# A change to a kernel

A Trainium2 kernel in Tile. Each change is traced through the code before it is run; then its result is given, and at the end why.

## The inputs

From the reference program:

~~~python
D_MODEL = 1024
BATCH = 1
SEQ = 128
DEPTH = 1
DEC_BATCH = 1
DEC_SEQ = 512
PAST_LEN = 256
GRID_W = 64
HEAD_DIM = 64
MIX_A = D_MODEL // 2
MIX_B = D_MODEL // 4
MIX_C = D_MODEL - MIX_A - MIX_B
N_HEADS_A = MIX_A // (2 * HEAD_DIM)
KEY_DIM_B = HEAD_DIM
VAL_DIM_B = HEAD_DIM
N_HEADS_B = MIX_B // VAL_DIM_B
N_HEADS_C = MIX_C // HEAD_DIM
N_KV_C = N_HEADS_C // 2
GQA_GROUP = N_HEADS_C // N_KV_C
D_FF = 4 * D_MODEL
Q_BLOCK = 128
CHUNK = 64
ROPE_THETA = 10000.0
ROPE_AXIS_PAIRS = HEAD_DIM // 4
ALPHA = (2 * DEPTH) ** 0.25
BETA = (8 * DEPTH) ** -0.25
LN_EPS = 1e-6
RMS_EPS = 1e-6
F_MIN = 1e-6
PROJ_SIZES = (MIX_A, MIX_A, MIX_A,
              N_HEADS_B * KEY_DIM_B, N_HEADS_B * KEY_DIM_B,
              N_HEADS_B * KEY_DIM_B,
              N_HEADS_B * VAL_DIM_B, N_HEADS_B * VAL_DIM_B,
              MIX_C, N_KV_C * HEAD_DIM, N_KV_C * HEAD_DIM)
N_IN = sum(PROJ_SIZES)
kernel_name = 'hybrid_diffusion_diffattn_hgrn2_gqa_step'
~~~

The reference program's inputs, by name, type and shape:

~~~text
x_prompt: float32 [1, 128, 1024]
x_sample: float32 [1, 512, 1024]
cache_a_k: float32 [1, 1, 256, 4, 2, 64]
cache_a_v: float32 [1, 1, 256, 4, 128]
cache_c_k: float32 [1, 1, 256, 2, 64]
cache_c_v: float32 [1, 1, 256, 2, 64]
state_b_fwd: float32 [1, 1, 4, 64, 64]
state_b_bwd: float32 [1, 1, 4, 64, 64]
c: float32 [1, 1024]
c_ctx: float32 [1024]
w_ada: float32 [1, 1024, 6144]
b_ada: float32 [1, 6144]
w_in: float32 [1, 1024, 3328]
w_out: float32 [1, 1024, 1024]
lam_q1: float32 [1, 64]
lam_k1: float32 [1, 64]
lam_q2: float32 [1, 64]
lam_k2: float32 [1, 64]
subln_g: float32 [1, 128]
lb_logits_fwd: float32 [1, 256]
lb_logits_bwd: float32 [1, 256]
gnorm_g: float32 [1, 64]
qnorm_g: float32 [1, 64]
knorm_g: float32 [1, 64]
ln1_g: float32 [1, 1024]
ln1_b: float32 [1, 1024]
ln2_g: float32 [1, 1024]
ln2_b: float32 [1, 1024]
w_ff1: float32 [1, 1024, 4096]
w_ff2: float32 [1, 4096, 1024]
~~~

## The kernel

This version passes the check below. Parts that the changes do not touch are left out, as marked.

~~~python
import itertools
import math
from contextlib import ExitStack
import numpy as np
import concourse.bass as bass
import concourse.tile as tile
from concourse import mybir
from concourse._compat import with_exitstack
F32 = mybir.dt.float32
F32R = mybir.dt.float32r
U8 = mybir.dt.uint8
AF = mybir.ActivationFunctionType
# ... lines 13 to 15 left out
P = 128
D = 1024
NK = D // P
NTOK = 640
NT = NTOK // P
NLAT = 512
NPAST = 256
NKEY = NLAT + NPAST
NKC = NKEY // P
HD = 64
# ... lines 26 to 29 left out
HALF = NTOK // 2
ALPHA = 2.0 ** 0.25
LAM_INIT = 0.8 - 0.6 * math.exp(0.0)
# ... lines 33 to 39 left out
GMAX = 3 * P
NWS = 5
NWR = 2
COL_QA, COL_KA, COL_VA = 0, 512, 1024
COL_QB, COL_FF, COL_FB, COL_IB = 1536, 1792, 2048, 2304
COL_C = 2816
def f32(ap):
    return ap.bitcast(F32)
@with_exitstack
# ... lines 49 to 72 stand in the diff
    G.memset(one, 1.0)
    xh = ctile("xh", [P, NK, NTOK], F32R)
    xl = ctile("xl", [P, NK, NTOK], F32R)
    def split(hi, lo, src):
        A.copy(hi, src)
        V.tensor_tensor(lo, src, f32(hi), op=ALU.subtract)
    def wslots(name, src, cols, kper, row0=0, nslot=None, queue=None):
        n = sum(w for _, w in cols)
        nslot = nslot or NK // kper
        out = []
        for s in range(nslot):
            raw = wp.tile([P, kper * n], F32, tag="wr", name=f"{name}_r{s}", bufs=NWR)
            lo = wp.tile([P, kper * n], F32R, tag="wl", name=f"{name}_l{s}", bufs=NWS)
            hi = wp.tile([P, kper * n], F32R, tag="wh", name=f"{name}_h{s}", bufs=NWS)
            lv = lo.rearrange("p (k n) -> p k n", n=n)
            rv = raw.rearrange("p (k n) -> p k n", n=n)
            off = 0
            r0 = row0 + s * kper * P
            for c0, w in cols:
                (queue or nc.sync).dma_start(
                    rv[:, :, off : off + w],
                    src[r0 : r0 + kper * P, c0 : c0 + w].rearrange("(k p) n -> p k n", p=P),
                )
                off += w
            split(hi, lo, raw)
            hv = hi.rearrange("p (k n) -> p k n", n=n)
            for k in range(kper):
                out.append((hv[:, k, :], lv[:, k, :]))
        return out
    def mm3(ps, s, m, start, stop):
        PE.matmul(ps, s[0], m[0], start=start, stop=False)
        PE.matmul(ps, s[0], m[1], start=False, stop=False)
        PE.matmul(ps, s[1], m[0], start=False, stop=stop)
    def xcols(k, c0, n):
        return (xh[:, k, c0 : c0 + n], xl[:, k, c0 : c0 + n])
    cs = ctile("cs", [P, NK, P], F32R)
    def ada_rows(pool_ps, r, name, parts, c0s):
        n = 2 * P
        off = 0
        for c0, w in c0s:
            nc.gpsimd.dma_start(r[4:5, off : off + w], T["b_ada"][:, c0 : c0 + w])
            off += w
        ps = pool_ps(name)
        for k in range(NK):
            PE.matmul(ps[:, :n], cs[:, k, :], parts[k][0], start=(k == 0), stop=False)
            PE.matmul(ps[:, :n], cs[:, k, :], parts[k][1], start=False, stop=(k == NK - 1))
        A.copy(r[0:4, :], ps[0:4, :n])
        return r
    masks = ctile("masks", [P, 6, P], U8)
    sc1 = ctile("sc1", [P, NK, 2])
# ... lines 123 to 129 stand in the diff
    mixed = mixed_pool.tile([P, NK, NTOK], F32, tag="mixed", name="mixed")
    ib = mixed[:, 0:2, :].rearrange("p a (b c) -> p (a b c)", c=P).rearrange("p (t v) -> p t v", v=256)
    gb = mixed[:, 2:4, :].rearrange("p a (b c) -> p (a b c)", c=P).rearrange("p (t v) -> p t v", v=256)
    ob = mixed[:, 6:8, :].rearrange("p a (b c) -> p (a b c)", c=P).rearrange("p (t v) -> p t v", v=256)
# ... lines 134 to 161 stand in the diff
                    nc.sync.dma_start(
                        raw[:, :, i, :],
                        T["w_ada"][s * 512 : (s + 1) * 512, c0 : c0 + P].rearrange("(k p) n -> p k n", p=P),
# ... lines 165 to 184 stand in the diff
                for k in range(4):
                    parts.append((hi[:, k].rearrange("p a b -> p (a b)"), lo[:, k].rearrange("p a b -> p (a b)")))
            r = ada_rows(lambda nm: pp.tile([P, 512], F32, tag="ada", name=f"psada_{nm}"),
                         sp.tile([5, 2 * P], F32, tag="adar", name=f"adar{j}", bufs=2),
# ... lines 189 to 204 stand in the diff
        for t in range(NT):
            A.copy(ib[:, t, :], acc[t][:, 0:256])
            V.tensor_copy(gb[:, t, :], acc[t][:, 256:512])
    p1 = big.enter_context(tc.tile_pool(name="p1", bufs=1, reuse_waits="tile"))
    pps = big.enter_context(tc.tile_pool(name="p1ps", bufs=2, space=PSUM, reuse_waits="tile"))
    def ps_mm(name):
        return pps.tile([P, 512], F32, tag="mm", name=name, bufs=2)
    def ps_o(name):
        return pps.tile([P, 512], F32, tag="o", name=name, bufs=2)
    def ps_s(name):
        return pps.tile([P, 1024], F32, tag="s", name=name, bufs=2)
    def p1t(tag, shape, dtype=F32, bufs=1, name=None):
        return p1.tile(shape, dtype, tag=tag, name=name or tag, bufs=bufs)
# ... lines 218 to 230 left out
    for i, nm in enumerate(("lam_q1", "lam_k1", "lam_q2", "lam_k2")):
# ... lines 232 to 236 left out
    A.activation(lam[:, 0:2], lam[:, 0:2], AF.Exp)
    V.tensor_tensor(lam[:, 2:3], lam[:, 0:1], lam[:, 1:2], op=ALU.subtract)
    V.tensor_scalar_add(lam[:, 2:3], lam[:, 2:3], LAM_INIT)
    A.activation(lam[:, 3:4], lam[:, 2:3], AF.Abs)
    V.tensor_scalar_max(lam[:, 3:4], lam[:, 3:4], 1.0)
    V.reciprocal(lam[:, 4:5], lam[:, 3:4])
    V.tensor_tensor(lam[:, 5:6], lam[:, 2:3], lam[:, 4:5], op=ALU.mult)
    V.tensor_scalar(lam[:, 5:6], lam[:, 5:6], -1.0, None, op0=ALU.mult)
    V.tensor_tensor(lam[:, 6:7], lam[:, 4:5], lam[:, 4:5], op=ALU.mult)
    V.tensor_scalar(lam[:, 6:7], lam[:, 6:7], EPS, LN_FLOOR, op0=ALU.mult, op1=ALU.max)
# ... lines 247 to 257 stand in the diff
    V.tensor_tensor(lbt[:, 3, :], lbt[:, 2, :], lbt[:, 2, :], op=ALU.subtract)
    V.tensor_scalar(lbt[:, 4, :], lbt[:, 3, :], -1.0, 1.0, op0=ALU.mult, op1=ALU.add)
    def halves(ps):
        return ps.rearrange("p (a b) -> p a b", a=2)[:, :, 0:HALF]
    def hv(t):
        return t.rearrange("p (a b) -> p a b", a=2)
    def fm_gemm(ps, wk, c0):
        for k in range(NK):
            h, l = wk[k][0][:, c0 : c0 + P], wk[k][1][:, c0 : c0 + P]
            for st, mv, first, last in ((h, xh, True, False), (h, xl, False, False), (l, xh, False, True)):
                for a in range(2):
                    PE.matmul(ps[:, a * 512 : a * 512 + HALF], st, mv[:, k, a * HALF : (a + 1) * HALF],
                              start=first and k == 0, stop=last and k == NK - 1)
    def sigmoid_(t):
        A.activation(t, t, AF.Exp, scale=-1.0)
        A.activation(t, t, AF.Ln, bias=one)
# ... lines 274 to 280 stand in the diff
        sigmoid_(x)
        V.tensor_scalar(x, x, lbt[:, 4, h : h + 1], lbt[:, 3, h : h + 1], op0=ALU.mult, op1=ALU.add)
        V.tensor_scalar_max(x, x, F_MIN)
        V.tensor_scalar(k, x, -1.0, 1.0, op0=ALU.mult, op1=ALU.add)
        A.activation(x, x, AF.Ln)
        V.tensor_tensor_scan(b[0:HD], scanm[0:HD], x[0:HD], 0.0, op0=ALU.mult, op1=ALU.add)
        V.tensor_tensor_scan(b[HD:P, ::-1], scanm[HD:P], x[HD:P, ::-1], 0.0, op0=ALU.mult, op1=ALU.add)
        bk[h], bb[h] = k, b
    def fb_chunk(i):
# ... lines 290 to 292 left out
        wk = wslots(f"wfb{i}", T["w_in"], cols, 4)
# ... lines 294 to 298 left out
    def qb_chunk():
        wk = wslots("wqb", T["w_in"], ((COL_QB, 256),), 4)
        for j in range(2):
# ... lines 302 to 307 left out
            bq.append(q)
    lq, lk = {}, {}
    for i, L in enumerate(LEVELS):
        lqk = p1t(("u0", "u1", "u2", "u10")[i], [P, 2, GMAX], name=f"b_lqk{L}")
        G.memset(lqk, 0.0)
        lq[L], lk[L] = lqk[:, 0, :], lqk[:, 1, :]
    def mrep(i, n):
# ... lines 315 to 326 stand in the diff
        nc.gpsimd.dma_start(st[0:HD, 1, :], T["state_b_fwd"][h])
        nc.gpsimd.dma_start(st[HD:P, NT - 1, :], T["state_b_bwd"][h])
        bc = b.rearrange("p (c t) -> p c t", t=P)
        A.activation(dec[0:HD], bc[0:HD, :, P - 1], AF.Exp)
        A.activation(dec[HD:P], bc[HD:P, :, 0], AF.Exp)
        A.activation(qhat, b, AF.Exp)
        V.tensor_tensor(qhat, qhat, q, op=ALU.mult)
        khts = []
        for c0, ncg in GROUPS:
            n = ncg * P
            t0 = c0 * P
# ... lines 338 to 344 stand in the diff
                                bc[r, c0 : c0 + ncg, e : e + 1].to_broadcast([HD, ncg, P]), op=ALU.subtract)
            A.activation(kh[:, 0:n], kh[:, 0:n], AF.Exp, scale=-1.0)
            V.tensor_tensor(kh[:, 0:n], kh[:, 0:n], kv, op=ALU.mult)
            pt = ps_o(f"pskht{h}{c0}")
            for c in range(ncg):
                PE.transpose(pt[:, c * P : (c + 1) * P], kh[:, c * P : (c + 1) * P], ident)
            kht = p1t("b_kht", [P, GMAX], bufs=2, name=f"b_kht{h}{c0}")
            A.copy(kht[:, 0:n], pt[:, 0:n])
            khts.append(kht)
            def level_mm(dst, kt, qt, rows_=slice(0, P)):
# ... lines 355 to 401 left out
        for (c0, ncg), kht in zip(GROUPS, khts):
# ... lines 403 to 414 left out
        po = ps_o(f"psob{h}")
# ... lines 416 to 421 left out
    def b_final():
# ... lines 423 to 430 left out
        A.activation(ss, ss, AF.Ln, scale=1.0 / HD, bias=eps)
        A.activation(ss, ss, AF.Exp, scale=-0.5)
        V.tensor_tensor(o4, o4, ss.rearrange("p (g o) -> p g o", o=1).to_broadcast([P, NT * NHB, HD]), op=ALU.mult)
        V.tensor_tensor(o4, o4, gng.rearrange("p (o v) -> p o v", o=1).to_broadcast([P, NT * NHB, HD]), op=ALU.mult)
        V.tensor_scalar_max(sq, g1, X_FLOOR)
        sigmoid_(sq)
        V.tensor_tensor(sq, sq, g1, op=ALU.mult)
        V.tensor_tensor(o1, o1, sq, op=ALU.mult)
        for i in range(2):
            pt = ps_s(f"psbt{i}")
# ... lines 441 to 472 stand in the diff
        g.kl = p1t("a_kl", [P, NKEY], F32R, name=f"kl{g.name}")
        for lo, n, srcs in ((0, NLAT, [z[:, g.kcol : g.kcol + P] for z in g.z[1:]]),
                            (NLAT, NPAST, [g.ck[:, 0, :], g.ck[:, 1, :]])):
            pk = ps_o(f"psk{g.name}{lo}")
            for i, s in enumerate(srcs):
                PE.transpose(pk[:, i * P : (i + 1) * P], s, ident)
            for m in range(2):
                r = slice(m * HD, (m + 1) * HD)
                for r2 in (slice(0, HD), slice(HD, P)):
                    A.copy(g.kd[m][r2, lo : lo + n], pk[r, 0:n])
                V.tensor_tensor(g.kl[r, lo : lo + n], pk[r, 0:n], f32(g.kd[m][r, lo : lo + n]), op=ALU.subtract)
    def queries(g, pairs):
        g.q = {}
        for j, (col, ms) in enumerate(pairs):
# ... lines 487 to 489 left out
            for hf, (tag, m) in enumerate(ms):
                qt = p1t(("a_q0", "a_q1", "b_k0", "b_k1")[tag], [P, NLAT], F32R, name=f"q{g.name}{tag}")
                src = pq[hf * HD : (hf + 1) * HD, :]
# ... lines 493 to 505 left out
    def softmax_map(g, tag, t, sm, col, name):
        qt, m = g.q[tag]
        ps = ps_s(f"pss{name}")
        qs = slice((t - 1) * P, t * P)
        r = slice(m * HD, (m + 1) * HD)
        for lo, n in ((0, 512), (512, 256)):
            PE.matmul(ps[:, lo : lo + n], qt[:, qs], g.kd[m][:, lo : lo + n], start=True, stop=False)
            PE.matmul(ps[:, lo : lo + n], qt[r, qs], g.kl[r, lo : lo + n], start=False, stop=True)
        nm = p1t("a_nm", [P, 1], bufs=4, name=f"nm{name}")
        V.tensor_reduce(nm, ps[:, 0:NKEY], axis=AX.X, op=ALU.max, negate=True)
        pr = p1t(f"u{next(p_count) % 3}", [P, NKEY], name=f"p{name}")
# ... lines 517 to 528 stand in the diff
            mm3(po, (g.vh[:, c, :], g.vl[:, c, :]), (h, l), c == 0, c == NKC - 1)
    pt_count = itertools.count()
    p_count = itertools.count()
    def pt_tiles(name):
        i = next(pt_count) % 2
        return [[p1t(f"u{4 + 4 * i + 2 * j + s}", [P, 3, 256], F32R, name=f"t{j}{s}{name}") for s in range(2)]
                for j in range(2)]
    def a_gemm(h):
        g = new_grp(f"A{h}", T["cache_a_k"][:, h * P : (h + 1) * P], T["cache_a_v"][:, h * P : (h + 1) * P])
        g.kcol = P
        wk = wslots(f"wa{h}", T["w_in"], [(c + h * P, P) for c in (COL_QA, COL_KA, COL_VA)], 2)
        for t in range(NT):
            ps = ps_mm(f"psA{h}{t}")
# ... lines 542 to 557 stand in the diff
        A.activation(sq[:, 0:n], po, AF.Square)
        pm = ps_o(f"psms{h}{c0}")
        PE.matmul(pm[:, 0:n], onesn, sq[:, 0:n], start=True, stop=True)
        A.activation(sq[:, 0:n], pm[:, 0:n], AF.Ln, bias=epsA)
        A.activation(sq[:, 0:n], sq[:, 0:n], AF.Exp, scale=-0.5)
        V.scalar_tensor_tensor(mixed[:, h, c0 : c0 + n], po, subc, sq[:, 0:n], op0=ALU.mult, op1=ALU.mult)
    def a_ctx(g, h):
        ps = ps_s(f"pscs{h}").rearrange("p (m k) -> p m k", m=2)
        for m in range(2):
            r = slice(m * HD, (m + 1) * HD)
            PE.matmul(ps[:, m, 0:P], g.cqk[r, 0, :], g.cqk[r, 2, :], start=True, stop=True)
        nm = p1t("a_cnm", [P, 2], bufs=2, name=f"cnm{h}")
        sm = p1t("a_csm", [P, 2], bufs=2, name=f"csm{h}")
        V.tensor_reduce(nm, ps[:, :, 0:P], axis=AX.X, op=ALU.max, negate=True)
        pr = p1t("b_b0", [P, 512], name=f"cp{h}")
# ... lines 573 to 575 left out
        V.reciprocal(sm, sm)
        V.tensor_tensor(sm, sm, cvec, op=ALU.mult)
        V.tensor_scalar(pr[:, P : 2 * P], pr[:, P : 2 * P], sm[:, 1:2], None, op0=ALU.mult)
        V.scalar_tensor_tensor(pr[:, 0:P], pr[:, 0:P], sm[:, 0:1], pr[:, P : 2 * P], op0=ALU.mult, op1=ALU.add)
        pt = ps_o(f"psct{h}")
        PE.transpose(pt[:, 0:P], pr[:, 0:P], ident)
        A.copy(pr[:, 2 * P : 3 * P], pt[:, 0:P])
        po = ps_o(f"psco{h}")
        PE.matmul(po[:, 0:P], g.z[0][:, 2 * P : 3 * P], pr[:, 2 * P : 3 * P], start=True, stop=True)
        a_norm(po[:, 0:P], P, h, 0)
# ... lines 586 to 608 stand in the diff
        wk = wslots("wc", T["w_in"], ((COL_C, 512),), 2)
        for t in range(NT):
            ps = ps_mm(f"psC{t}")
            for k in range(NK):
                mm3(ps, xcols(k, t * P, P), wk[k], k == 0, k == NK - 1)
            sq = p1t("tmp", [P, GMAX], bufs=3, name=f"csq{t}")
            ss = p1t("c_ss", [P, 6], bufs=2, name=f"css{t}")
            A.activation(sq, ps[:, 0:384], AF.Square)
            V.tensor_reduce(ss, sq.rearrange("p (g v) -> p g v", v=HD), axis=AX.X, op=ALU.add)
# ... lines 618 to 627 stand in the diff
                            ss.rearrange("p (g o) -> p g o", o=1).to_broadcast([P, 6, HD]), op=ALU.mult)
            for lo, n, gg in ((0, 4, qng), (256, 2, kng)):
                zz = zn[:, lo : lo + n * HD].rearrange("p (g v) -> p g v", v=HD)
                V.tensor_tensor(zz, zz, gg.rearrange("p (o v) -> p o v", o=1).to_broadcast([P, n, HD]), op=ALU.mult)
            if t == 0:
                A.copy(z[:, 384:512], ps[:, 384:512])
# ... lines 634 to 643 stand in the diff
        for j in range(4):
            n = j // 2
            r = slice(n * HD, (n + 1) * HD)
            PE.matmul(ps[:, n, (j % 2) * P : (j % 2 + 1) * P], g.cqs[j][r, :], g.cqk[r, 2, :], start=True, stop=True)
        nm = p1t("c_cnm", [P, 4])
        sm = p1t("c_csm", [P, 4])
        V.tensor_reduce(nm.rearrange("p (n m) -> p n m", n=2), ps[:, :, 0:256].rearrange("p n (m k) -> p n m k", m=2), axis=AX.X, op=ALU.max, negate=True)
        pr = p1t("b_b0", [P, 512], name="cpC")
        for j in range(4):
            A.activation(pr[:, j * P : (j + 1) * P], ps[:, j // 2, (j % 2) * P : (j % 2 + 1) * P], AF.Exp, bias=nm[:, j : j + 1],
                         accum_out=sm[:, j : j + 1])
        V.reciprocal(sm, sm)
        pv = pr.rearrange("p (m k) -> p m k", m=4)
        V.tensor_tensor(pv, pv, sm.rearrange("p (m o) -> p m o", o=1).to_broadcast([P, 4, P]), op=ALU.mult)
        pt = ps_o("pscct")
        for j in range(4):
            PE.transpose(pt[:, j * P : (j + 1) * P], pr[:, j * P : (j + 1) * P], ident)
        A.copy(pr, pt)
        po = ps_o("pscco")
        PE.matmul(po, g.z[0][:, 384:512], pr, start=True, stop=True)
        for j in range(4):
# ... lines 665 to 671 stand in the diff
        pc = ps_o("pscC")
        for i, c in enumerate((0, P, 256)):
            PE.transpose(pc[:, i * P : (i + 1) * P], g.z[0][:, c : c + P], ident)
        A.copy(g.cqk[:, 2, :], pc[:, 256:384])
        A.mul(g.cqk[0:HD, 0, :], pc[0:HD, 0:P], QSCALE)
        A.mul(g.cqk[0:HD, 1, :], pc[HD:P, 0:P], QSCALE)
        A.mul(cq[HD:P, 0, :], pc[0:HD, P : 2 * P], QSCALE)
        A.mul(cq[HD:P, 1, :], pc[HD:P, P : 2 * P], QSCALE)
        g.cqs = [g.cqk[:, 0, :], g.cqk[:, 1, :], cq[:, 0, :], cq[:, 1, :]]
# ... lines 681 to 707 stand in the diff
        if add_one:
            V.tensor_scalar_add(dst[:, k0 : k0 + 2, :], pv, 1.0)
        else:
            V.tensor_copy(dst[:, k0 : k0 + 2, :], pv)
    def ada_r(c0, getps, r):
        wk = wslots(f"wad{c0}", T["w_ada"], ((c0, 256),), 4)
        return ada_rows(lambda nm: getps(f"psada{nm}"), r, f"c{c0}", wk, ((c0, 256),))
    def ada_bcast(r, p0, dst, off, getps, name):
        pm = getps(f"psab{name}{off}")
        for v in range(2):
            PE.matmul(pm[:, v * 256 : (v + 1) * 256], sel[p0 : p0 + 5, v * P : (v + 1) * P], r, start=True, stop=True)
        for v in range(2):
            A.copy(dst[v][:, off : off + 256], pm[:, v * 256 : (v + 1) * 256])
# ... lines 721 to 723 left out
    fb_chunk(1)
    b_head(1)
    ga = [a_gemm(0)]
# ... lines 727 to 735 stand in the diff
                ada_cols(3 * D + i * 256, sh2, 2 * i, False)
        if h == 2:
# ... lines 738 to 751 stand in the diff
            split(xh[:, k, lo : lo + n], xl[:, k, lo : lo + n], mixed[:, k, lo : lo + n])
    big.close()
    xnp = ctx.enter_context(tc.tile_pool(name="xnp", bufs=1, reuse_waits="tile"))
    xn = xnp.tile([P, NT, D], F32, tag="xn", name="xn")
    for t in range(NT):
        nc.gpsimd.dma_start(xn[:, t, :], T["x_prompt"] if t == 0 else T["x_sample"][(t - 1) * P : t * P, :])
# ... lines 758 to 763 left out
    rowp = ctx.enter_context(tc.tile_pool(name="rowp", bufs=1, reuse_waits="tile"))
# ... lines 765 to 770 left out
    def small(tag, shape, name, bufs=2):
        return rowp.tile(shape, F32, tag=tag, name=name, bufs=bufs)
    def residual(t, n, ps, grow, alpha):
        sl = slice(n * 512, (n + 1) * 512)
        g = grow[1 if t == 0 else 0]
        tmp = small("t2k", [P, 512], f"rt{alpha}{t}{n}", 3)
        V.tensor_tensor(tmp, ps, g, op=ALU.mult)
        if alpha is None:
# ... lines 779 to 793 stand in the diff
            pt = ps_f(f"psh{t}{q}")
            for k in range(4):
                kk = q * 4 + k
                PE.transpose(pt[:, k * P : (k + 1) * P], xn[:, t, kk * P : (kk + 1) * P], ident)
# ... lines 798 to 805 stand in the diff
    torder = (0, 1, 2, 3, 4)
    for n in range(2):
        g1r = gate_rows(g1rows, "g1", n)
        wk = wslots(f"wo{n}", T["w_out"], ((n * 512, 512),), 2)
        for t in torder:
            ps = ps_f(f"pswo{n}{t}")
# ... lines 812 to 819 stand in the diff
        for q in range(2):
            r = htile(f"{nm}{q}")[:, 0:512]
            nc.gpsimd.dma_start(r, T[nm][:, q * 512 : (q + 1) * 512].to_broadcast([P, 512]))
            out.append(r)
        return out
    l1 = [row_halves("ln1_g"), row_halves("ln1_b")]
    for q in range(2):
        for i in range(2):
            A.mul(l1[i][q], l1[i][q], ALPHA)
    hid = []
    def ff1_unit(i, a, wk, j):
        ps = ps_f(f"psf{i}{a}")
        for k in range(NK):
            h, l = wk[k][0][:, j * P : (j + 1) * P], wk[k][1][:, j * P : (j + 1) * P]
            sl = slice(a * HALF, (a + 1) * HALF)
# ... lines 835 to 840 left out
    for c in range(NF // 2):
        wk = wslots(f"wf{c}", T["w_ff1"], ((c * 256, 256),), 4)
# ... lines 843 to 852 left out
        if 2 <= c < 2 + NT:
            t = c - 2
            for q in range(2):
                sl = slice(q * 512, (q + 1) * 512)
# ... lines 857 to 861 left out
    for n in range(2):
# ... lines 863 to 865 left out
        for s in range(NF // 2):
            wk = wslots(f"wg{n}_{s}", T["w_ff2"], ((n * 512, 512),), 2, row0=s * 256, nslot=1)
            for j in range(2):
# ... lines 869 to 872 left out
                if i < last:
                    for t in range(NT):
                        ts_ = slice(t * P, (t + 1) * P)
                        mm3(acc[t], (hh[:, ts_], hl[:, ts_]), wk[j], i == 0, False)
        g2r = gate_rows(g1rows, "g2", n)
        if n == 1:
            l2 = [row_halves("ln2_g"), row_halves("ln2_b")]
        for t in range(NT):
            ts_ = slice(t * P, (t + 1) * P)
# ... lines 882 to 893 stand in the diff
    "x_prompt": (128, 1024), "x_sample": (512, 1024),
    "cache_a_k": (256, 512), "cache_a_v": (256, 512), "cache_c_k": (256, 128), "cache_c_v": (256, 128),
    "state_b_fwd": (4, 64, 64), "state_b_bwd": (4, 64, 64), "c": (8, 128), "c_ctx": (8, 128),
    "w_ada": (1024, 6144), "b_ada": (1, 6144), "w_in": (1024, 3328), "w_out": (1024, 1024),
    "lam_q1": (1, 64), "lam_k1": (1, 64), "lam_q2": (1, 64), "lam_k2": (1, 64), "subln_g": (1, 128),
    "lb_logits_fwd": (4, 64), "lb_logits_bwd": (4, 64), "gnorm_g": (1, 64), "qnorm_g": (1, 64),
# ... lines 900 to 908 left out
def _constants():
# ... lines 910 to 924 left out
    masks = np.stack(m, axis=1).astype(f).reshape(P, 6 * P)
    scanm = np.ones((P, NTOK), f)
    scanm[:, ::P] = 0.0
    sel = np.zeros((5, 2, P), f)
    sel[[0, 2, 4], 0] = 1.0
    sel[[1, 3, 4], 1] = 1.0
    return {"k_ident": np.eye(P, dtype=f), "k_rope_c": lay(cd), "k_rope_s": lay(sd), "k_masks": masks,
            "k_scanm": scanm, "k_sel": sel.reshape(5, 2 * P)}
def kernel(**inputs):
# ... lines 934 to 937 left out
    def add(name, a):
# ... lines 939 to 947 left out
    for name, shape, _ in _OUTS:
# ... lines 949 to 953 left out
~~~

## The check

Each version is built for the chip and then run in the instruction-level simulator with its race detector on. The run must end, and the outputs must be finite and agree with the reference within bounds. A version can fail by a data race, a semaphore race, a deadlock, NaN or inf, wrong values, a read of memory that it has not written, or a refusal by the build. The simulator fills memory that was never written with NaN and refuses most reads of bytes that still belong to an earlier tile. Tile gives a tile its slot at its first write; tiles of one tag take their slots in the order in which the code first writes them, while other ready work may be reordered; a deadlock over slots is found when the kernel is built.

## Change 1, to the kernel above

~~~diff
--- before.py
+++ after.py
@@ -49,24 +49,14 @@
 def hybrid_layer_kernel(ctx: ExitStack, tc: tile.TileContext, T):
     nc = tc.nc
     V, A, G, PE = nc.vector, nc.scalar, nc.gpsimd, nc.tensor
+    A.preload_act_table_set("natural_log_exp_and_others")
     const = ctx.enter_context(tc.tile_pool(name="const", bufs=1))
     wp = ctx.enter_context(tc.tile_pool(name="wp", bufs=NWS))
     def ctile(name, shape, dtype=F32):
         return const.tile(shape, dtype, tag=name, name=name)
     ident = ctile("ident", [P, P])
-    rows = ctile("rowsin", [37, P])
     sel = ctile("sel", [P, 2 * P])
     g1rows = ctile("g1rows", [P, 2 * P])
-    nc.sync.dma_start(rows[0:8, :], T["c"])
-    nc.sync.dma_start(rows[8:16, :], T["c_ctx"])
-    nc.sync.dma_start(ident, T["k_ident"])
-    nc.gpsimd.dma_start(rows[16:24, :], T["ln1_g8"])
-    nc.gpsimd.dma_start(rows[24:32, :], T["ln1_b8"])
-    nc.gpsimd.dma_start(rows[32:33, :], T["subln_g"])
-    nc.gpsimd.dma_start(rows[33:37, 0:HD], T["lb_logits_fwd"])
-    nc.gpsimd.dma_start(rows[33:37, HD:P], T["lb_logits_bwd"])
-    for i in range(4):
-        nc.gpsimd.dma_start(sel[32 * i : 32 * i + 5, :], T["k_sel"])
     eps = ctile("eps", [P, 1])
     one = ctile("one", [P, 1])
     G.memset(eps, EPS)
@@ -123,7 +113,7 @@
     sh1 = ctile("sh1", [P, NK, 2])
     sc2 = ctile("sc2", [P, NK, 2])
     sh2 = ctile("sh2", [P, NK, 2])
-    colc = ctile("colc", [P, 37])
+    colc = ctile("colc", [P, 21])
     selc = sel[0:5].rearrange("p (v m) -> p v m", v=2)[:, :, 0]
     big = ctx.enter_context(ExitStack())
     mixed_pool = big.enter_context(tc.tile_pool(name="mixp", bufs=1))
@@ -134,28 +124,31 @@
     with ExitStack() as sctx:
         sp = sctx.enter_context(tc.tile_pool(name="startsb", bufs=1, reuse_waits="tile"))
         pp = sctx.enter_context(tc.tile_pool(name="startps", bufs=1, space=PSUM, reuse_waits="tile"))
+        crow = sp.tile([16, P], F32, tag="crow", name="crow")
+        rows = sp.tile([21, P], F32, tag="rows", name="rows")
+        nc.sync.dma_start(crow[0:8, :], T["c"])
+        nc.scalar.dma_start(crow[8:16, :], T["c_ctx"])
+        nc.scalar.dma_start(ident, T["k_ident"])
+        for i in range(4):
+            nc.gpsimd.dma_start(sel[32 * i : 32 * i + 5, :], T["k_sel"])
+        zc = sp.tile([P, NK * P], F32, tag="zc", name="zc")
+        G.memset(zc, 0.0)
         ps0 = pp.tile([P, 512], F32, tag="misc", name="ps_rows")
-        PE.transpose(ps0[:, 0:37], rows, ident[0:37, 0:37])
-        V.tensor_copy(colc, ps0[:, 0:37])
+        PE.transpose(ps0[:, 0:16], crow, ident[0:16, 0:16])
         sil = sp.tile([P, 16], F32, tag="sil", name="sil")
         sg = sp.tile([P, 16], F32, tag="sg", name="sg")
-        A.activation(sg, colc[:, 0:16], AF.Exp, scale=-1.0)
+        A.activation(sg, ps0[:, 0:16], AF.Exp, scale=-1.0)
         V.tensor_scalar_add(sg, sg, 1.0)
         V.reciprocal(sg, sg)
-        V.tensor_tensor(sil, colc[:, 0:16], sg, op=ALU.mult)
-        zc = sp.tile([P, NK * P], F32, tag="zc", name="zc")
-        G.memset(zc, 0.0)
-        A.copy(cs.rearrange("p a b -> p (a b)"), zc)
+        V.tensor_tensor(sil, ps0[:, 0:16], sg, op=ALU.mult)
+        V.tensor_copy(cs.rearrange("p a b -> p (a b)"), zc)
         silv = sil.rearrange("p (v k) -> p k v", v=2)
         V.tensor_copy(cs[:, :, 0:2], silv)
         V.tensor_tensor(cs[:, :, 2:4], silv, f32(cs[:, :, 0:2]), op=ALU.subtract)
-        mf = sp.tile([P, 6 * P], F32, tag="mf", name="mf")
-        nc.gpsimd.dma_start(mf, T["k_masks"])
-        G.tensor_copy(masks.rearrange("p a b -> p (a b)"), mf)
         def ada_load(j):
             parts = []
             for s in range(2):
-                raw = sp.tile([P, 4, 2, P], F32, tag="adar0", name=f"adaw{j}_{s}", bufs=4)
+                raw = sp.tile([P, 4, 2, P], F32, tag="adar0", name=f"adaw{j}_{s}", bufs=8)
                 lo = sp.tile([P, 4, 2, P], F32R, tag="adal", name=f"adal{j}_{s}", bufs=4)
                 hi = sp.tile([P, 4, 2, P], F32R, tag="adah", name=f"adah{j}_{s}", bufs=4)
                 for i, c0 in enumerate((D + j * P, j * P)):
@@ -165,20 +158,39 @@
                     )
                 parts.append((hi, lo, raw))
             return parts
-        xt = []
-        ada_next = ada_load(0)
-        for t in range(NT):
-            x_t = sp.tile([P, D], F32, tag=f"x{t}", name=f"x{t}")
-            nc.sync.dma_start(x_t, T["x_prompt"] if t == 0 else T["x_sample"][(t - 1) * P : t * P, :])
-            xt.append(x_t)
-        wgi = None
+        def x_load(j):
+            x_j = sp.tile([P, NT, P], F32, tag="x", name=f"x{j}", bufs=4)
+            csl = slice(j * P, (j + 1) * P)
+            nc.sync.dma_start(x_j[:, 0, :], T["x_prompt"][:, csl])
+            nc.sync.dma_start(x_j[:, 1:NT, :], T["x_sample"][:, csl].rearrange("(t p) n -> p t n", p=P))
+            return x_j
+        ahead = 3
+        ada_q, x_q = [], []
+        for j in range(ahead):
+            ada_q.append(ada_load(j))
+            x_q.append(x_load(j))
         acc = [pp.tile([P, 512], F32, tag=f"acc{t}", name=f"acc{t}") for t in range(NT)]
+        w01 = []
         for j in range(NK):
-            ada = ada_next
-            if j == 0:
-                w01 = wslots("wib", T["w_in"], ((COL_IB, 512),), 2)
-            if j + 1 < NK:
-                ada_next = ada_load(j + 1)
+            ada, x_j = ada_q[j], x_q[j]
+            if j % 2 == 0:
+                w01 += wslots(f"wib{j}", T["w_in"], ((COL_IB, 512),), 2, row0=j * P, nslot=1)
+            if j + ahead < NK:
+                ada_q.append(ada_load(j + ahead))
+                x_q.append(x_load(j + ahead))
+            if j == 2:
+                nc.gpsimd.dma_start(rows[0:8, :], T["ln1_g8"])
+                nc.gpsimd.dma_start(rows[8:16, :], T["ln1_b8"])
+                nc.gpsimd.dma_start(rows[16:17, :], T["subln_g"])
+                nc.gpsimd.dma_start(rows[17:21, 0:HD], T["lb_logits_fwd"])
+                nc.gpsimd.dma_start(rows[17:21, HD:P], T["lb_logits_bwd"])
+                mf = sp.tile([P, 6 * P], F32, tag="mf", name="mf")
+                nc.gpsimd.dma_start(mf, T["k_masks"])
+                G.tensor_copy(masks.rearrange("p a b -> p (a b)"), mf)
+            if j == 6:
+                ps1 = pp.tile([P, 512], F32, tag="misc", name="ps_rows1")
+                PE.transpose(ps1[:, 0:21], rows, ident[0:21, 0:21])
+                V.tensor_copy(colc, ps1[:, 0:21])
             parts = []
             for hi, lo, raw in ada:
                 split(hi, lo, raw)
@@ -189,16 +201,16 @@
                          f"s{j}", parts, ((D + j * P, P), (j * P, P)))
             px = pp.tile([P, 512], F32, tag="xt", name=f"psx{j}")
             for t in range(1, NT):
-                PE.transpose(px[:, (t - 1) * P : t * P], xt[t][:, j * P : (j + 1) * P], ident)
+                PE.transpose(px[:, (t - 1) * P : t * P], x_j[:, t, :], ident)
             pm = pp.tile([P, 512], F32, tag="misc", name=f"psm{j}")
-            PE.transpose(pm[:, 0:P], xt[0][:, j * P : (j + 1) * P], ident)
+            PE.transpose(pm[:, 0:P], x_j[:, 0, :], ident)
             PE.matmul(pm[:, P : P + 2], r[:, 0:P], selc, start=True, stop=True)
             PE.matmul(pm[:, P + 2 : P + 4], r[:, P : 2 * P], selc, start=True, stop=True)
             V.tensor_scalar_add(sc1[:, j, :], pm[:, P : P + 2], 1.0)
             V.tensor_copy(sh1[:, j, :], pm[:, P + 2 : P + 4])
             xm = sp.tile([P, NTOK], F32, tag="xm", name=f"xm{j}", bufs=2)
-            V.tensor_scalar(xm[:, 0:P], pm[:, 0:P], sc1[:, j, 1:2], sh1[:, j, 1:2], op0=ALU.mult, op1=ALU.add)
-            V.tensor_scalar(xm[:, P:NTOK], px, sc1[:, j, 0:1], sh1[:, j, 0:1], op0=ALU.mult, op1=ALU.add)
+            A.activation(xm[:, 0:P], pm[:, 0:P], AF.Identity, scale=sc1[:, j, 1:2], bias=sh1[:, j, 1:2])
+            A.activation(xm[:, P:NTOK], px, AF.Identity, scale=sc1[:, j, 0:1], bias=sh1[:, j, 0:1])
             split(xh[:, j, :], xl[:, j, :], xm)
             for t in range(NT):
                 mm3(acc[t], xcols(j, t * P, P), w01[j], j == 0, j == NK - 1)
@@ -247,11 +259,11 @@
     cvec = lam[:, 4:6]
     epsA = lam[:, 6:7]
     subc = p1t("subc", [P, 1])
-    V.tensor_scalar(subc, colc[:, 32:33], 1.0 - LAM_INIT, None, op0=ALU.mult)
+    V.tensor_scalar(subc, colc[:, 16:17], 1.0 - LAM_INIT, None, op0=ALU.mult)
     onesn = p1t("onesn", [P, P])
     G.memset(onesn, 1.0 / P)
     lbt = p1t("lbt", [P, 5, NHB])
-    V.tensor_tensor(lbt[:, 0, :], colc[:, 33:37], colc[:, 33:37], op=ALU.subtract)
+    V.tensor_tensor(lbt[:, 0, :], colc[:, 17:21], colc[:, 17:21], op=ALU.subtract)
     A.activation(lbt[:, 0, :], lbt[:, 0, :], AF.Exp)
     V.reciprocal(lbt[:, 1, :], lbt[:, 0, :])
     V.tensor_tensor(lbt[:, 2, :], lbt[:, 0, :], lbt[:, 1, :], op=ALU.mult)
@@ -274,7 +286,7 @@
         A.activation(t, t, AF.Exp, scale=-1.0)
     bk, bb = {}, {}
     def gates(h, ps):
-        x = p1t("b_xs", [P, NTOK], name=f"b_xs{h}")
+        x = p1t(("b_xs", "a_vh")[h % 2], [P, NTOK], name=f"b_xs{h}")
         k = p1t(f"b_k{h % 2}", [P, NTOK], name=f"b_k{h}")
         b = p1t(f"b_b{h % 2}", [P, NTOK], name=f"b_b{h}")
         V.tensor_scalar_max(hv(x), halves(ps), X_FLOOR)
@@ -315,12 +327,12 @@
         return masks[:, i : i + 1, :].to_broadcast([P, n, P])
     def b_head(h):
         k, b = bk[h], bb[h]
-        q = p1t("u6", [P, NTOK], name=f"b_q2{h}")
+        q = p1t(("u6", "a_kd0")[h % 2], [P, NTOK], name=f"b_q2{h}")
         src = bq[h // 2][(h % 2) * HD : (h % 2 + 1) * HD, :]
         A.copy(q[0:HD], src)
         A.copy(q[HD:P], src)
-        att = p1t("u7", [P, NTOK], name=f"b_att{h}")
-        qhat = p1t("u8", [P, NTOK], name=f"b_qh{h}")
+        att = p1t(("u7", "a_kd1")[h % 2], [P, NTOK], name=f"b_att{h}")
+        qhat = p1t(("u8", "a_kl")[h % 2], [P, NTOK], name=f"b_qh{h}")
         dec = p1t("b_dec", [P, NT], bufs=2, name=f"b_dec{h}")
         st = p1t("b_st", [P, NT, HD], name=f"b_st{h}")
         stn = p1t("b_stn", [P, HD], bufs=2, name=f"b_stn{h}")
@@ -338,7 +350,7 @@
             sl = slice(t0, t0 + n)
             av = att[:, sl].rearrange("p (c t) -> p c t", t=P)
             qv, kv, bv = q[:, sl], k[:, sl], b[:, sl]
-            kq = p1t("u9", [P, 2, GMAX], name=f"b_kq{h}{c0}")
+            kq = p1t(("u9", "a_vl")[h % 2], [P, 2, GMAX], name=f"b_kq{h}{c0}")
             kh, q8 = kq[:, 0, :], kq[:, 1, :]
             for r, e in ((slice(0, HD), P - 1), (slice(HD, P), 0)):
                 V.tensor_tensor(kh[r, 0:n].rearrange("p (c t) -> p c t", t=P), bc[r, c0 : c0 + ncg, :],
@@ -441,32 +453,34 @@
             for t in range(NT):
                 PE.transpose(pt[:, t * P : (t + 1) * P], ob[:, t, i * P : (i + 1) * P], ident)
             A.copy(mixed[:, 4 + i, :], pt[:, 0:NTOK])
-    def rope(dst, src, t, nh, name):
+    def rope(dst, src, tmp, t, nh):
         def br(tab):
             return tab[:, t : t + 1, :].to_broadcast([P, nh, HD])
-        tmp = p1t("tmp", [P, GMAX], bufs=3, name=f"a_rt{name}")
-        tv = tmp[:, 0 : nh * HD]
         V.tensor_tensor(dst.rearrange("p (h d) -> p h d", d=HD), src.rearrange("p (h d) -> p h d", d=HD),
                         br(rope_c), op=ALU.mult)
-        V.tensor_tensor(tv.rearrange("p (h i two) -> p h i two", h=nh, two=2),
+        V.tensor_tensor(tmp.rearrange("p (h i two) -> p h i two", h=nh, two=2),
                         src.rearrange("p (h i two) -> p h i two", h=nh, two=2)[:, :, :, ::-1],
                         rope_s[:, t : t + 1, :].rearrange("p o (i two) -> p o i two", two=2).to_broadcast([P, nh, 32, 2]),
                         op=ALU.mult)
-        V.tensor_tensor(dst, dst, tv, op=ALU.add)
+        V.tensor_tensor(dst, dst, tmp, op=ALU.add)
     class Grp:
         pass
     def new_grp(name, ck, cv):
         g = Grp()
         g.name = name
-        g.ck = p1t("b_kht", [P, 2, P], bufs=2, name=f"ck{name}")
-        g.cv = p1t("b_kht", [P, 2, P], bufs=2, name=f"cv{name}")
-        nc.gpsimd.dma_start(g.ck, ck.rearrange("(c p) n -> p c n", p=P))
-        nc.gpsimd.dma_start(g.cv, cv.rearrange("(c p) n -> p c n", p=P))
-        g.vh = p1t("a_vh", [P, NKC, P], F32R, name=f"vh{name}")
-        g.vl = p1t("a_vl", [P, NKC, P], F32R, name=f"vl{name}")
+        g.src = (ck, cv)
         g.z = []
         return g
-    def v_cache(g):
+    def cache(g):
+        g.ck = p1t("b_kht", [P, 2, P], bufs=2, name=f"ck{g.name}")
+        g.cv = p1t("b_kht", [P, 2, P], bufs=2, name=f"cv{g.name}")
+        for dst, src in zip((g.ck, g.cv), g.src):
+            nc.gpsimd.dma_start(dst, src.rearrange("(c p) n -> p c n", p=P))
+    def values(g):
+        g.vh = p1t("a_vh", [P, NKC, P], F32R, name=f"vh{g.name}")
+        g.vl = p1t("a_vl", [P, NKC, P], F32R, name=f"vl{g.name}")
+        for t in range(4):
+            split(g.vh[:, t, :], g.vl[:, t, :], g.z[1 + t][:, g.vcol : g.vcol + P])
         split(g.vh[:, 4:6, :], g.vl[:, 4:6, :], g.cv)
     def keys(g):
         g.kd = [p1t(f"a_kd{m}", [P, NKEY], F32R, name=f"kd{m}{g.name}") for m in range(2)]
@@ -517,12 +531,12 @@
         A.activation(pr, ps[:, 0:NKEY], AF.Exp, bias=nm, accum_out=sm[:, col : col + 1])
         return pr
     def transpose_p(pr, th, tl, i, name):
-        pt = ps_s(f"pst{name}")
-        for c in range(NKC):
-            PE.transpose(pt[:, c * P : (c + 1) * P], pr[:, c * P : (c + 1) * P], ident)
-        pv = pt[:, 0:NKEY].rearrange("p (c t) -> p c t", t=P)
         for s in range(2):
-            split(th[s][:, :, i * P : (i + 1) * P], tl[s][:, :, i * P : (i + 1) * P], pv[:, 3 * s : 3 * s + 3, :])
+            pt = ps_o(f"pst{name}{s}")
+            for c in range(3):
+                PE.transpose(pt[:, c * P : (c + 1) * P], pr[:, (3 * s + c) * P : (3 * s + c + 1) * P], ident)
+            split(th[s][:, :, i * P : (i + 1) * P], tl[s][:, :, i * P : (i + 1) * P],
+                  pt[:, 0:384].rearrange("p (c t) -> p c t", t=P))
     def av(po, g, th, tl):
         for c in range(NKC):
             h, l = th[c // 3][:, c % 3, :], tl[c // 3][:, c % 3, :]
@@ -542,16 +556,16 @@
             for k in range(NK):
                 mm3(ps[:, 0:384], xcols(k, t * P, P), wk[k], k == 0, k == NK - 1)
             if t == 0:
-                z = p1t("a_zc", [P, 512], name=f"zA{h}{t}")
+                z = p1t("a_zc", [P, 512], bufs=2, name=f"zA{h}{t}")
                 A.copy(z[:, 0:384], ps[:, 0:384])
                 nc.gpsimd.dma_start(T["new_a_k"][:, h * P : (h + 1) * P], z[:, P : 2 * P])
                 nc.gpsimd.dma_start(T["new_a_v"][:, h * P : (h + 1) * P], z[:, 2 * P : 3 * P])
             else:
-                z = p1t("a_z", [P, 384], bufs=4, name=f"zA{h}{t}")
-                rope(z[:, 0:256], ps[:, 0:256], t - 1, 4, f"A{h}{t}")
-                split(g.vh[:, t - 1, :], g.vl[:, t - 1, :], ps[:, 256:384])
+                z = p1t("a_z", [P, 512], bufs=4, name=f"zA{h}{t}")
+                rope(z[:, 0:256], ps[:, 0:256], z[:, 256:512], t - 1, 4)
+                A.copy(z[:, 256:384], ps[:, 256:384])
             g.z.append(z)
-        v_cache(g)
+        g.vcol = 256
         return g
     def a_norm(po, n, h, c0):
         sq = p1t("b_b1", [P, 256], name=f"sq{h}{c0}")
@@ -586,23 +600,43 @@
     def a_attn(g, h):
         queries(g, [(0, ((2 * (h % 2), 0), (2 * (h % 2) + 1, 1)))])
         keys(g)
+        values(g)
         ctx_qk(g, (0,), P)
         a_ctx(g, h)
+        units = []
         for pr_i in range(2):
-            th, tl = pt_tiles(f"A{h}{pr_i}")
             for i in range(2):
-                t = 1 + 2 * pr_i + i
-                nm = f"A{h}{t}"
-                sm = p1t("a_sm", [P, 2], bufs=3, name=f"sm{nm}")
-                pr = [softmax_map(g, 2 * (h % 2) + m, t, sm, m, f"{nm}{m}") for m in range(2)]
-                V.reciprocal(sm, sm)
-                V.tensor_tensor(sm, sm, cvec, op=ALU.mult)
-                A.mul(pr[1], pr[1], sm[:, 1:2])
-                V.scalar_tensor_tensor(pr[0], pr[0], sm[:, 0:1], pr[1], op0=ALU.mult, op1=ALU.add)
-                transpose_p(pr[0], th, tl, i, nm)
+                units.append(a_unit(g, h, pr_i, i))
+        pipeline(units)
+    def a_unit(g, h, pr_i, i):
+        t = 1 + 2 * pr_i + i
+        nm = f"A{h}{t}"
+        def s1():
+            sm = p1t("a_sm", [P, 2], bufs=3, name=f"sm{nm}")
+            pr = [softmax_map(g, 2 * (h % 2) + m, t, sm, m, f"{nm}{m}") for m in range(2)]
+            V.reciprocal(sm, sm)
+            V.tensor_tensor(sm, sm, cvec, op=ALU.mult)
+            A.mul(pr[1], pr[1], sm[:, 1:2])
+            V.scalar_tensor_tensor(pr[0], pr[0], sm[:, 0:1], pr[1], op0=ALU.mult, op1=ALU.add)
+            return pr[0]
+        def s3(th, tl):
             po = ps_o(f"psav{h}{pr_i}")
             av(po[:, 0:256], g, th, tl)
             a_norm(po[:, 0:256], 256, h, P + pr_i * 256)
+        return s1, s3, i, nm
+    def pipeline(units):
+        prs, pts, tail = {}, {}, []
+        for n in range(len(units) + 2):
+            if n < len(units):
+                prs[n] = units[n][0]()
+            m = n - 1
+            if 0 <= m < len(units):
+                _, _, i, nm = units[m]
+                pts[m] = pt_tiles(nm) if i == 0 else pts[m - 1]
+                transpose_p(prs[m], pts[m][0], pts[m][1], i, nm)
+            m = n - 2
+            if 0 <= m < len(units) and units[m][2] == 1:
+                units[m][1](*pts[m])
     def c_gemm():
         g = new_grp("C", T["cache_c_k"], T["cache_c_v"])
         g.kcol = 256
@@ -618,10 +652,10 @@
             A.activation(ss, ss, AF.Ln, scale=1.0 / HD, bias=eps)
             A.activation(ss, ss, AF.Exp, scale=-0.5)
             if t == 0:
-                z = p1t("a_zc", [P, 512], name="zC0")
+                z = p1t("a_zc", [P, 512], bufs=2, name="zC0")
                 zn = z[:, 0:384]
             else:
-                z = p1t("a_z", [P, 384], bufs=4, name=f"zC{t}")
+                z = p1t("a_z", [P, 512], bufs=4, name=f"zC{t}")
                 zt = p1t("tmp", [P, GMAX], bufs=3, name=f"zn{t}")
                 zn = zt[:, 0:384]
             V.tensor_tensor(zn.rearrange("p (g v) -> p g v", v=HD), ps[:, 0:384].rearrange("p (g v) -> p g v", v=HD),
@@ -634,10 +668,11 @@
                 nc.gpsimd.dma_start(T["new_c_k"], z[:, 256:384])
                 nc.gpsimd.dma_start(T["new_c_v"], z[:, 384:512])
             else:
-                rope(z, zn, t - 1, 6, f"C{t}")
-                split(g.vh[:, t - 1, :], g.vl[:, t - 1, :], ps[:, 384:512])
+                rt = p1t("tmp", [P, GMAX], bufs=3, name=f"rt{t}")
+                rope(z[:, 0:384], zn, rt, t - 1, 6)
+                A.copy(z[:, 384:512], ps[:, 384:512])
             g.z.append(z)
-        v_cache(g)
+        g.vcol = 384
         return g
     def c_ctx(g):
         ps = ps_s("psccs").rearrange("p (n k) -> p n k", n=2)
@@ -665,7 +700,7 @@
             c_out(po[:, j * P : (j + 1) * P], j, 0, P)
     def c_out(po, j, c0, n):
         src = po[(j // 2) * HD : (j // 2 + 1) * HD, :]
-        V.tensor_copy(mixed[(j % 2) * HD : (j % 2 + 1) * HD, 6 + j // 2, c0 : c0 + n], src)
+        A.copy(mixed[(j % 2) * HD : (j % 2 + 1) * HD, 6 + j // 2, c0 : c0 + n], src)
     def c_ctx_qk(g):
         cqk = p1t("b_xs", [P, 5, P], name="cqkC")
         g.cqk, cq = cqk[:, 0:3, :], cqk[:, 3:5, :]
@@ -681,27 +716,30 @@
     def c_attn(g):
         queries(g, [(0, ((0, 0), (1, 0))), (P, ((2, 1), (3, 1)))])
         keys(g)
+        values(g)
         c_ctx_qk(g)
         c_ctx(g)
-        for pr_i in range(2):
-            for j in range(4):
-                th, tl = pt_tiles(f"C{pr_i}{j}")
-                for i in range(2):
-                    t = 1 + 2 * pr_i + i
-                    nm = f"C{t}{j}"
-                    sm = p1t("c_sm", [P, 1], bufs=3, name=f"sm{nm}")
-                    pr = softmax_map(g, j, t, sm, 0, nm)
-                    V.reciprocal(sm, sm)
-                    V.tensor_scalar(pr, pr, sm, None, op0=ALU.mult)
-                    transpose_p(pr, th, tl, i, nm)
-                po = ps_o(f"psavC{pr_i}{j}")
-                av(po[:, 0:256], g, th, tl)
-                c_out(po[:, 0:256], j, P + pr_i * 256, 256)
+        pipeline([c_unit(g, pr_i, j, i) for pr_i in range(2) for j in range(4) for i in range(2)])
+    def c_unit(g, pr_i, j, i):
+        t = 1 + 2 * pr_i + i
+        nm = f"C{t}{j}"
+        def s1():
+            sm = p1t("c_sm", [P, 1], bufs=3, name=f"sm{nm}")
+            pr = softmax_map(g, j, t, sm, 0, nm)
+            V.reciprocal(sm, sm)
+            A.mul(pr, pr, sm)
+            return pr
+        def s3(th, tl):
+            po = ps_o(f"psavC{pr_i}{j}")
+            av(po[:, 0:256], g, th, tl)
+            c_out(po[:, 0:256], j, P + pr_i * 256, 256)
+        return s1, s3, i, nm
     def ada_cols(c0, dst, k0, add_one):
         wk = wslots(f"wad{c0}", T["w_ada"], ((c0, 256),), 4)
         r = const.tile([5, 2 * P], F32, tag="adar", name=f"adar{c0}")
-        ada_rows(lambda nm: ps_mm(f"psada{nm}"), r, f"c{c0}", wk, ((c0, 256),))
-        pm = ps_o(f"psac{c0}")
+        pm = ps_mm(f"psada{c0}")
+        ada_rows(lambda nm: pm, r, f"c{c0}", wk, ((c0, 256),))
+        pm = pm[:, 256:260]
         for i in range(2):
             PE.matmul(pm[:, 2 * i : 2 * i + 2], r[:, i * P : (i + 1) * P], selc, start=True, stop=True)
         pv = pm[:, 0:4].rearrange("p (a b) -> p a b", b=2)
@@ -727,9 +765,11 @@
     b_head(2)
     b_head(3)
     b_final()
+    cache(ga[0])
     a_attn(ga[0], 0)
     for h in range(1, NHA):
         ga.append(a_gemm(h))
+        cache(ga[h])
         a_attn(ga[h], h)
         if h == 1:
             for i in range(4):
@@ -738,14 +778,15 @@
             for i in range(4):
                 ada_cols(4 * D + i * 256, sc2, 2 * i, True)
     gc = c_gemm()
+    cache(gc)
     for i in range(4):
         ada_r(2 * D + i * 256, ps_mm, g1rows[32 * i : 32 * i + 5, :])
     c_attn(gc)
     a2 = ctile("a2", [P, NK, 2])
     b2 = ctile("b2", [P, NK, 2])
     for v in range(2):
-        V.tensor_tensor(a2[:, :, v], sc2[:, :, v], colc[:, 16:24], op=ALU.mult)
-        V.tensor_tensor(b2[:, :, v], sc2[:, :, v], colc[:, 24:32], op=ALU.mult)
+        V.tensor_tensor(a2[:, :, v], sc2[:, :, v], colc[:, 0:8], op=ALU.mult)
+        V.tensor_tensor(b2[:, :, v], sc2[:, :, v], colc[:, 8:16], op=ALU.mult)
     V.tensor_tensor(b2, b2, sh2, op=ALU.add)
     for lo, n in ((0, 384), (384, 256)):
         for k in range(NK):
@@ -779,15 +820,22 @@
             V.tensor_tensor(xn[:, t, sl], xn[:, t, sl], tmp, op=ALU.add)
         else:
             V.scalar_tensor_tensor(xn[:, t, sl], xn[:, t, sl], alpha, tmp, op0=ALU.mult, op1=ALU.add)
-    def normalize(t, tagn):
-        bs = small("bs", [P, 2, 6], f"bs{tagn}{t}")
-        mv = small("mv", [P, 2], f"mv{tagn}{t}")
-        for n in range(2):
-            V.bn_stats(bs[:, n, :], xn[:, t, n * 512 : (n + 1) * 512])
-        V.bn_aggr(mv, bs)
+    stats = {}
+    def half_stats(t, n, tagn):
+        if n == 0:
+            stats[t] = rowp.tile([P, 2, 6], F32, tag=f"bs{t}", name=f"bs{tagn}{t}")
+        V.bn_stats(stats[t][:, n, :], xn[:, t, n * 512 : (n + 1) * 512])
+    def mean_rstd(t, tagn):
+        mv = small("mv", [P, 3], f"mv{tagn}{t}")
+        V.bn_aggr(mv[:, 0:2], stats[t])
         A.activation(mv[:, 1:2], mv[:, 1:2], AF.Ln, bias=eps)
         A.activation(mv[:, 1:2], mv[:, 1:2], AF.Exp, scale=-0.5)
-        V.tensor_scalar(xn[:, t, :], xn[:, t, :], mv[:, 0:1], mv[:, 1:2], op0=ALU.subtract, op1=ALU.mult)
+        V.tensor_scalar(mv[:, 2:3], mv[:, 0:1], -1.0, None, op0=ALU.mult)
+        return mv[:, 2:3], mv[:, 1:2]
+    def normalize(t):
+        nmu, rstd = mean_rstd(t, "a")
+        V.tensor_tensor(nmu, nmu, rstd, op=ALU.mult)
+        A.activation(xn[:, t, :], xn[:, t, :], AF.Identity, scale=rstd, bias=nmu)
     def to_h2(t):
         v = 1 if t == 0 else 0
         for q in range(2):
@@ -798,8 +846,8 @@
             h2 = small("t2k", [P, 4, P], f"h2{t}{q}", 3)
             for k in range(4):
                 kk = q * 4 + k
-                V.tensor_scalar(h2[:, k, :], pt[:, k * P : (k + 1) * P], a2[:, kk, v : v + 1], b2[:, kk, v : v + 1],
-                                op0=ALU.mult, op1=ALU.add)
+                A.activation(h2[:, k, :], pt[:, k * P : (k + 1) * P], AF.Identity,
+                             scale=a2[:, kk, v : v + 1], bias=b2[:, kk, v : v + 1])
             ksl = slice(q * 4, (q + 1) * 4)
             split(xh[:, ksl, t * P : (t + 1) * P], xl[:, ksl, t * P : (t + 1) * P], h2)
     torder = (1, 2, 0, 3, 4)
@@ -812,8 +860,9 @@
             for k in range(NK):
                 mm3(ps, xcols(k, t * P, P), wk[k], k == 0, k == NK - 1)
             residual(t, n, ps, g1r, ALPHA)
+            half_stats(t, n, "a")
             if n == 1:
-                normalize(t, "a")
+                normalize(t)
                 to_h2(t)
     def row_halves(nm):
         out = []
@@ -882,12 +931,13 @@
             for i in range(last, NF):
                 mm3(acc[t], (xh[:, i % 8, ts_], xl[:, i % 8, ts_]), wall[i], False, i == NF - 1)
             residual(t, n, acc[t], g2r, None)
+            half_stats(t, n, "b")
             if n == 1:
-                normalize(t, "b")
+                nmu, rstd = mean_rstd(t, "b")
                 for q in range(2):
                     sl = slice(q * 512, (q + 1) * 512)
-                    V.tensor_tensor(xn[:, t, sl], xn[:, t, sl], l2[0][q], op=ALU.mult)
-                    V.tensor_tensor(xn[:, t, sl], xn[:, t, sl], l2[1][q], op=ALU.add)
+                    V.scalar_tensor_tensor(xn[:, t, sl], xn[:, t, sl], nmu, l2[0][q], op0=ALU.add, op1=ALU.mult)
+                    V.scalar_tensor_tensor(xn[:, t, sl], xn[:, t, sl], rstd, l2[1][q], op0=ALU.mult, op1=ALU.add)
                     dst = T["y_prompt"] if t == 0 else T["y_sample"][(t - 1) * P : t * P, :]
                     nc.sync.dma_start(dst[:, sl], xn[:, t, sl])
 _SHAPES = {
~~~

### Trace

1. Hunks in order.
- Preamble: adds `preload_act_table_set`; drops `rows` [37,P] and its DMAs from const.
- `colc` becomes [P,21].
- Start block: `crow`, `rows`, `zc`; `adar0` goes from 4 to 8 slots; column-block `x` tiles in 4 slots; `wib` loaded per even j; `rows`/`mf` loaded at j=2; `ps1` at j=6; `xm` made on ScalarE.
- `subc`, `lbt` reindexed.
- `gates`/`b_head`: odd heads move to tags a_vh, a_kd0, a_kd1, a_kl, a_vl.
- `rope` takes `tmp`; `cache` and `values` split out of `new_grp`.
- `transpose_p` uses two "o" banks; `a_z` widens to 512 columns, `a_zc` gets two slots.
- `a_attn`/`c_attn` become a software pipeline; `c_out` goes to ScalarE; `ada_cols` shares one mm bank.
- `a2`/`b2` reindexed; norms become `half_stats`, `mean_rstd` and Identity.

2. Preamble. The Trainium skill's ScalarE page lists a set `natural_log_exp_and_others` holding exp and ln, with copy and identity as filler in every set. A preload alters no data. How the builder handles the call is not shown.

3. Start rows. `crow[0:8]` and `crow[8:16]` fill all 16 rows before the transpose with `ident[0:16, 0:16]`. `V.tensor_tensor(sil, ps0[:, 0:16], sg)` has one PSUM input, which is legal. `rows` is filled by 0:8, 8:16, 16:17 and both halves of 17:21, so 21 rows with no hole. Columns are then g 0..7, b 8..15, subln 16, logits 17..20. The later reads are `colc[:, 16:17]`, `colc[:, 17:21]`, `colc[:, 0:8]` and `colc[:, 8:16]`. All match.

4. Start slots. Does the read-ahead lock up? Before the loop, loads 0, 1, 2 hold 6 of 8 raw slots and 3 of 4 x slots. At j=0, load 3 takes raw slots 7 and 8 and x slot 4. At j=1, load 4 needs the slots of load 0, freed by split 0 and the x0 transposes, both written at j=0. At j=4, load 7 needs load 3's; at j=5..7 nothing is loaded. `lo`/`hi` get slots only at `split`, two per j out of 4. No wait points forward.

5. `w01 += wslots(f"wib{j}", ..., row0=j * P, nslot=1)` gives two entries per even j: j=0 rows 0..255, j=2 rows 256..511, j=6 rows 768..1023. `w01[7]` is the second entry of j=6. Four wl/wh slots out of five; wr needs only its split.

6. PSUM in the start pool: misc, ada, xt, acc0..4 is 8 banks. `ps1` at j=6 sits between psm5 and psm6 on "misc"; psm5 ends when the ScalarE xm read is done, and ps1 ends at the `colc` copy. The x layout is right: `x_j[:, 0, :]` is the prompt, `x_j[:, 1:NT, :]` the sample tiles, transposed to columns (t-1)*P. Identity with [P,1] scale and bias computes the same affine, as the skill's ScalarE page gives `func(scale * in + bias)`.

7. Start SBUF in bytes. const: ident 512, sel 1024, g1rows 1024, xh+xl 40960, cs 4096, masks 768, adar 1024, small tiles about 544: 49952. wp: 2*4096 + 10*4096 = 49152. mixed 20480. Start: crow and rows 1024, zc 4096, sil/sg 128, adar0 32768, adal+adah 32768, x 10240, mf 3072, adar 2048, xm 5120: 91264. It fits by about 2,000.

8. p1 space grows by 2048 (`a_z`) plus 2048 (`a_zc`). Budget is about 208 KiB less 119584, about 93,200. Visible tags: eleven u tags 33792, five a_v/a_k tags 15360, b_xs 2560, b_k and b_b 10240, a_q 4096, tmp 4608, a_z 8192, a_zc 4096, b_kht 3072, b_st/b_stn/b_dec about 1856, onesn 512, small about 736: 89120. The rope tables, scanm, norm gains and `bq` are allocated in lines left out; rope tables and gains add near 2816 if F32, giving about 91936. Whether scanm (2560 more) and `bq` share a u tag or have their own is not printed. The total cannot be formed; this stays a residual risk.

9. Odd-head tags. Sizes: [P,640] in F32 is 2560 and `kq` is 3072, within 3072. a_vh is written by gates 1 and 3, then `values` of group 0; a_kd0, a_kd1, a_kl, a_vl by heads 1 and 3, then `keys`/`values`. Is anything of group 0 first written between? The former a_vh/a_vl allocation in `new_grp`, ahead of `b_head(3)`, is gone, and `a_gemm(0)` now writes only a_z/a_zc. Order closes.

10. `b_kht`: heads use two slots each; `cache(ga[0])` follows `b_final()`, so ck/cv come after the last kht. ck is freed by `keys`, cv by `values`, both before the next `cache`. `g.ck` is set before `keys` reads it for A0..A3 and C.

11. `rope`. For A, `z[:, 256:512]` is scratch of 4*64; the add reads it, then `A.copy(z[:, 256:384], ...)` overwrites, a tracked write-after-read. Values read columns `vcol`=256..383, written. For C, `rt` is 384 wide with nh=6, and V sits at 384..511 with `vcol`=384. tmp takes csq, zn, rt: three slots, as the old scratch did. a_z tiles of group h+1 wait on `values(h)` and `keys(h)`, earlier in code.

12. Pipeline in A: does the three-way pr rotation deadlock? Unit 0 takes u0, u1; unit 1 takes u2, u0. At n=1, `s1(1)` precedes `transpose_p(prs[0])` in code, yet its second exp needs u0, which pr[0] of unit 0 still holds. The releasing transposes need only unit 0's finished pr, "o" banks and u4..u7. The new `pt = ps_o(...)` takes "o", while `softmax_map` holds "s", so no tag order puts those transposes behind the stalled exp, and ready work may be reordered. Unit 2 takes u1, u2, waiting on transpose(1); unit 3 takes u0, u1, waiting on transpose(2). Each wait needs only an earlier unit. Had the transposes stayed on "s", they would have queued behind `pss`; they do not.

13. "o" order per trip: two pst, then at odd units psav and psms. psav holds one bank while psms uses the other; both end in `a_norm`, and the next pst follows. At n=3, pst of unit 2 comes before psav of unit 1; unit 2's pr needs transpose(1), already ahead. No cycle. C: one pr per unit, released a trip later, three tags. p sets alternate u4..7 and u8..11; set k is read at n=2k+3 and reallocated at n=2k+5.

14. `c_out` and `A.mul(pr, pr, sm)`: ScalarE reading PSUM or SBUF with a [P,1] scale is legal. `A.copy` to other partition halves is the form `keys` uses.

15. `ada_cols`: the second matmuls use `start=True` on columns 256..259 of the bank whose columns 0..255 hold the rows. The skill's PSUM page says `first_mm` clears bits over the bank, not data. They also read `r`, written by `A.copy(r[0:4, :], ps[0:4, :n])`, so that read is finished. All four columns are written before `pv`.

16. Norms. "a": rstd*x + (-mean*rstd), right. "b": (x - mean)*g, then *rstd + b, right. `stats[t]` gets both halves (n=0, n=1) before `bn_aggr`; the "b" tile reuses bs{t} after "a" is aggregated. `residual` precedes `half_stats` in both places. rowp grows by under 300 bytes.

17. Weighing: no wrong index, unwritten byte or forward-only wait was found. The riskiest new access is unit 1's exp into u0, closed by `pt = ps_o(f"pst{name}{s}")`. The open item is p1 space; after that, a slot deadlock. The forecast is that the version passes.

Verdict before the run: it passes the check (chance of passing: 77 in 100).

### Result

The version passed the check.

## Why change 1 passed

A near version deadlocked:

~~~text
DeadlockException: Deadlock detected!
Tile adar3328_2958 (needed by I-2960, InstDMACopy from kernel.py::103) is waiting for a slot of tag 'adar' of pool 'const' (bufs=1); all of that tag's slots are held by adar3072_2923.
Tile b_st3_1955 (needed by I-1957, InstDMACopy from kernel.py::339) is waiting for a slot of tag 'b_st' of pool 'p1' (bufs=1); all of that tag's slots are held by b_st2_1759.
Tile b_kht20_1775 (needed by I-1776, InstTensorCopy from kernel.py::364) is waiting for a slot of tag 'b_kht' of pool 'p1' (bufs=2); all of that tag's slots are held by ckA0_1568, cvA0_1569.
[cut]
~~~

From that version to this one:

~~~diff
--- before.py
+++ after.py
@@ -469,10 +469,12 @@
         g = Grp()
         g.name = name
-        g.ck = p1t("b_kht", [P, 2, P], bufs=2, name=f"ck{name}")
-        g.cv = p1t("b_kht", [P, 2, P], bufs=2, name=f"cv{name}")
-        nc.gpsimd.dma_start(g.ck, ck.rearrange("(c p) n -> p c n", p=P))
-        nc.gpsimd.dma_start(g.cv, cv.rearrange("(c p) n -> p c n", p=P))
+        g.src = (ck, cv)
         g.z = []
         return g
+    def cache(g):
+        g.ck = p1t("b_kht", [P, 2, P], bufs=2, name=f"ck{g.name}")
+        g.cv = p1t("b_kht", [P, 2, P], bufs=2, name=f"cv{g.name}")
+        for dst, src in zip((g.ck, g.cv), g.src):
+            nc.gpsimd.dma_start(dst, src.rearrange("(c p) n -> p c n", p=P))
     def values(g):
         g.vh = p1t("a_vh", [P, NKC, P], F32R, name=f"vh{g.name}")
@@ -764,7 +766,9 @@
     b_head(3)
     b_final()
+    cache(ga[0])
     a_attn(ga[0], 0)
     for h in range(1, NHA):
         ga.append(a_gemm(h))
+        cache(ga[h])
         a_attn(ga[h], h)
         if h == 1:
@@ -775,4 +779,5 @@
                 ada_cols(4 * D + i * 256, sc2, 2 * i, True)
     gc = c_gemm()
+    cache(gc)
     for i in range(4):
         ada_r(2 * D + i * 256, ps_mm, g1rows[32 * i : 32 * i + 5, :])
~~~

The place most open to breaking was tag `b_kht`, two slots shared by the head scratch `kht` and the cache tiles `ck`/`cv`.

In the near version `new_grp` loaded both tiles, and `ga = [a_gemm(0)]` comes before `b_head(2)`. Their only releasing reads are in `keys` (`g.ck`) and `values` (`g.cv`), which `a_attn(ga[0], 0)` calls after `b_head(3)` and `b_final()`. The message says exactly this: `b_kht20_1775` waits while both slots are held by `ckA0_1568, cvA0_1569`. The waiting write is likely `A.copy(kht[:, 0:n], pt[:, 0:n])` of head 2. The waits on `b_st` and `adar` are likely consequences.

The order comes from the stated check, and the message shows the holders: slots of one tag go in code order, and a slot returns only after its tile's last use, here a read. `cache(ga[0])`, placed after `b_final()`, puts `ckA0` and `cvA0` behind the last `b_kht` of the heads and just ahead of their readers.

The kernel before the change also loaded both in `new_grp`. There `v_cache(g)` at the end of `a_gemm` read `g.cv`, so one slot came back before head 2. The change moved that read into `values`, which is why this version moves the loads as well.

On a chip. No chip run of this version is shown, and a pass in the simulator leaves that open.

The trace in hindsight. The forecast was right. Step 10 decided it, with "`cache(ga[0])` follows `b_final()`". Its "heads use two slots each" rests on the left-out `GROUPS`, but the deadlock needs only one `kht`.

No number failed recounting. The ranking in step 17 is wrong: it names "unit 1's exp into u0", closed by `ps_o`. On "s", the second map of unit 1 would hold one of the two slots, and the other frees after the exp into u2, so the code shows no lock there even without that line (not run). The lock that a run shows is the one of step 10, which step 17 passes over.

The result settles the space left open in step 8 and the preload call of step 2, for the build and simulator only.

To carry over. When a change moves the last read of a tile to a later function, list every other tile of its tag first written in between, and check that the slots left free still serve them.
